# A change to a kernel

A Trainium2 kernel in raw Bass. Each change is traced through the code before it is run; then its result is given, and at the end why.

## The inputs

From the reference program:

~~~python
D_MODEL = 1024
BATCH = 1
SEQ = 128
DEPTH = 2
DEC_BATCH = 1
DEC_SEQ = 512
PAST_LEN = 128
GRID_W = 64
N_EVEN = (DEPTH + 1) // 2
N_ODD = DEPTH // 2
N_MOD = 6
RMS_EPS = 1e-6
ROPE_THETA = 10000.0
NEG_INF = -1e30
Q_BLOCK = 128
CONV_DIM = 512
CONV_W = 3
HEAD_DIM_B = 64
N_HEADS_B = 8
N_KV_B = 2
WINDOW = 128
BAND_BLOCK = 128
EVEN_IN = 3 * CONV_DIM + (N_HEADS_B + 2 * N_KV_B) * HEAD_DIM_B
EVEN_OUT = CONV_DIM + N_HEADS_B * HEAD_DIM_B
N_HEADS_C = 8
Q_LORA = 384
KV_LORA = 256
NOPE_C = 64
ROPE_C = 32
V_DIM_C = 64
MLA_SCALE = (NOPE_C + ROPE_C) ** -0.5
CHUNK = 128
N_GROUPS_D = 4
GROUP_DIM_D = 128
D_D = N_GROUPS_D * GROUP_DIM_D
ODD_IN = Q_LORA + KV_LORA + ROPE_C + 2 * D_D
ODD_OUT = N_HEADS_C * V_DIM_C + D_D
PEER_HEADS = 8
PEER_DK = 256
N_KEYS = 128
N_EXPERTS = N_KEYS * N_KEYS
PEER_TOPK = 16
PEER_BLOCK = 128
kernel_name = "hybrid_diffusion_prefix_step"
~~~

The reference program's inputs, by name, type and shape:

~~~text
x_prompt: float32 [1, 128, 1024]
x_sample: float32 [1, 512, 1024]
cache_attn_k: float32 [1, 1, 128, 2, 64]
cache_attn_v: float32 [1, 1, 128, 2, 64]
cache_mla_ckv: float32 [1, 1, 128, 256]
cache_mla_krope: float32 [1, 1, 128, 32]
c: float32 [1, 1024]
c_ctx: float32 [1024]
w_mod: float32 [2, 1024, 6144]
b_mod: float32 [2, 6144]
g_norm1: float32 [2, 1024]
g_norm2: float32 [2, 1024]
ev_w_in: float32 [1, 1024, 2304]
ev_conv_w: float32 [1, 3, 512]
ev_sink: float32 [1, 8]
ev_w_out: float32 [1, 1024, 1024]
od_w_in: float32 [1, 1024, 1696]
od_g_qnorm: float32 [1, 384]
od_w_uq: float32 [1, 384, 768]
od_g_kvnorm: float32 [1, 256]
od_w_ukv: float32 [1, 256, 1024]
od_g_sgu: float32 [1, 512]
od_w_spatial: float32 [1, 4, 128, 128]
od_b_spatial: float32 [1, 4, 128]
od_w_out: float32 [1, 1024, 1024]
peer_wq: float32 [2, 1024, 2048]
peer_subkeys: float32 [2, 8, 2, 128, 128]
peer_u: float32 [2, 16384, 1024]
peer_v: float32 [2, 16384, 1024]
g_final: float32 [1024]
~~~

## The kernel

This version passes the check below. Parts that the changes do not touch are left out, as marked.

~~~python
import concourse.bass as bass
from concourse import mybir
from contextlib import ExitStack
P = 128
D, KD = 1024, 8
NP_TOK, NL_TOK = 128, 512
T, NT = 640, 5
HALF = 320
NKEY, PICKS = 128, 128
NH = 8
EPS = 1e-6
SCALE_B, SCALE_C = 64.0 ** -0.5, 96.0 ** -0.5
SPLIT, FOUND = 8, 8
GROUP = 4
# ... lines 15 to 17 left out
    def add(layer, kind, n, made=1, size=1024, together=False):
# ... lines 19 to 41 left out
    slot, before, loads, had = [], [], [], {}
# ... lines 43 to 56 left out
def build(nc, a):
    F, R, U32, BF = mybir.dt.float32, mybir.dt.float32r, mybir.dt.uint32, mybir.dt.bfloat16
    ALU, ACT, AX = mybir.AluOpType, mybir.ActivationFunctionType, mybir.AxisListType
    ctx = ExitStack()
    with ctx:
# ... lines 62 to 65 left out
        def at(name, shape, off, dt=F):
            return nc.alloc_sbuf_tensor_at(name, shape, dt, offset=off)
# ... lines 68 to 102 left out
        sink = sb("sink", [P, NH])
# ... lines 104 to 106 left out
        ss = sb("ss", [P, 8])
        c_cols = sb("c_cols", [P, KD, 2])
        tok = sb("tok", [P, 1])
        tokens, asides = sb("tokens", [P, NT - 1]), sb("asides", [P, NT - 1])
        tmp_at = end[0]
        tmp = sb("tmp", [P, 2, T])
        rstd = sb("rstd", [P, T])
        picks = at("picks", [P, 3, NT, PICKS], tmp_at)
        a_out_at = end[0]
        a_out = sb("a_out", [P, 2, T])
        work = end[0]
        room = base + slab_bytes - work
        assert room >= 62464, room
        y = at("y", [P, KD, T], work)
        kT = at("kT", [P, 768], work + 20480)
        vt = at("vt", [P, 6, P], work + 23552)
        u_pad = at("u_pad", [P, 648], work + 26624)
        gate_c = at("gate_c", [P, T], work + 29216)
        conv = at("conv", [P, 642], work + 31776)
        s_sb = at("s_sb", [P, 4, 512], work + 36416)
        pt_sb = at("pt_sb", [P, 2, 512], work + 44608)
        vv = at("vv", [P, NT, 512], work + 20480)
        vt1 = at("vt1", [P, 6, 512], work + 20480)
        cq = at("cq", [P, 3, T], work + 32768)
        ckv = at("ckv", [P, 2, T], work + 40448)
        ckv_old = at("ckv_old", [P, 2, P], work + 45568)
        kr = at("kr", [32, T], work + 46592)
        kr_rope = at("kr_rope", [32, 2, NL_TOK], work + 49152)
        p_sb = at("p_sb", [P, 2, T], work + 46592)
        pt1 = at("pt1", [P, T], work + 51712)
        ws_t = at("ws_t", [P, 4, P], work)
        b_s = at("b_s", [1, 4, P], work + 2048)
        g_sgu = at("g_sgu", [P, 512], work + 4096)
        cq_hi = at("cq_hi", [P, 3, T], act_at, R)
        cq_lo = at("cq_lo", [P, 3, T], act_at + 7680, R)
        ckv_hi = at("ckv_hi", [P, 2, 768], act_at + 15360, R)
        ckv_lo = at("ckv_lo", [P, 2, 768], act_at + 21504, R)
        k_head = at("k_head", [96, 2, 768], act_at + 27648)
        q_head = at("q_head", [96, 2, T], act_at + 33792)
        c_all = at("c_all", [P, 2, D], work + 54272)
        w_mod = at("w_mod", [P, BY_DVE, D], act_at)
        w_mod0 = at("w_mod0", [P, FIRST_MOD - BY_DVE, D], work)
        w_mod_b = at("w_mod_b", [P, 2, D], work + 36416)
        w_mod_d = [at(f"w_mod_d{i}", [P, D], (work + 49152, tmp_at)[i]) for i in range(2)]
        w_mod_c = at("w_mod_c", [P, 3, D], work + 20480)
        w_mod_v = [at(f"w_mod_v{i}", [P, D], act_at + 32768 + 4096 * i) for i in range(2)]
        w_mod_u = at("w_mod_u", [P, 4, D], work + 16384)
        unread_u = at("unread_u", [P, 2, D], work + 32768)
        unread = at("unread", [P, D], a_out_at)
        scores = at("scores", [P, NT, 16, NKEY], work)
        subk = at("subk", [P, 16, NKEY], work + 40960)
        cand = at("cand", [P, NH, 16, 16], work + 40960)
        top_v = at("top_v", [P, 16, 16], work + 49152)
        top_i = at("top_i", [P, 16, 16], work + 50176, U32)
        top_f = at("top_f", [P, 16, 16], work + 51200)
        best = at("best", [P, NH, 16], work + 52224)
        place = at("place", [P, NH, 16], work + 52736, U32)
        part_i = at("part_i", [P, NH, 16], work + 53248, U32)
        part_f = at("part_f", [P, NH, 16], work + 53760)
        gate_v = at("gate_v", [P, NT - 1, PICKS], work + 8192)
# ... lines 167 to 173 stand in the diff
        p_los = at("p_los", [P, SPLIT, NL_TOK], act_at + 16384, R)
        found = at("found", [P, FOUND, D], work + 16384)
        total = at("total", [P, D], a_out_at)
        unread_v = at("unread_v", [P, D], tmp_at)
        where = at("where", [P, 2, PICKS], work + 45056)
        where_i = at("where_i", [P, 2, PICKS], rope_at, U32)
        pick_act = at("pick_act", [P, PICKS], rope_at + 1024)
        part_now = at("part_now", [P, 8], rope_at + 1536)
        p_out = [at("p_out0", [P, 512], mask_at), at("p_out1", [P, 512], rope_at + 2048)]
        l_out = [at(f"l_out{i}", [P, NL_TOK], a_out_at + 2048 * i) for i in range(2)]
        gate_d = [nc.dram_tensor(f"gate_d{l}", (SPOTS + NL_TOK * PICKS, 1), F, kind="Internal").ap() for l in range(2)]
        gate_rows = [t[0:SPOTS].rearrange("(c p t) o -> c p (t o)", c=NKEY, p=P) for t in gate_d]
        act_p = [nc.dram_tensor(f"act_p{l}", (NKEY * P * NP_TOK, 1), F, kind="Internal").ap() for l in range(2)]
        act_p_rows = [t.rearrange("(t e) o -> t (e o)", t=NP_TOK) for t in act_p]
        acc = [ctx.enter_context(nc.psum_tensor(f"acc{i}", [P, 2, 512], F)) for i in range(2)]
        aux = [ctx.enter_context(nc.psum_tensor(f"aux{i}", [P, 2, 512], F)) for i in range(2)]
        const_in = sem("const_in")
        const1_in, cache_in, cache1_in = sem("const1_in"), sem("cache_in"), sem("cache1_in")
        raw_in = [sem(f"raw_in{i}") for i in range(SPLIT)]
        hi_done, lo_done, slot_ready = sem("hi_done"), sem("lo_done"), sem("slot_ready")
        made = sem("made")
        taken = [sem(f"taken{i}") for i in range(2)]
        mod_in = [sem(f"mod_in{i}") for i in range(FIRST_MOD)]
        mod_b_in = [sem(f"mod_b_in{i}") for i in range(2)]
        mod_d_in = [sem(f"mod_d_in{i}") for i in range(2)]
        mod_c_in = [sem(f"mod_c_in{i}") for i in range(3)]
        x_in, ones_in, c_cols_in, c_ready = sem("x_in"), sem("ones_in"), sem("c_cols_in"), sem("c_ready")
        mod_pe_used = sem("mod_pe_used")
        mod_used, silu_ready = sem("mod_used"), sem("silu_ready")
        mod_v_in = [sem(f"mod_v_in{i}") for i in range(2)]
        mod_u_in, mod_u_used = [sem(f"mod_u_in{i}") for i in range(4)], sem("mod_u_used")
        mod_v_used, mod_v_sum, c_in = sem("mod_v_used"), sem("mod_v_sum"), sem("c_in")
        dve_step, modulated = sem("dve_step"), sem("modulated")
        sq_ready, sq_used = sem("sq_ready"), sem("sq_used")
        var_ready, rstd_ready = sem("var_ready"), sem("rstd_ready")
        h_ready, hi_ready, lo_ready = sem("h_ready"), sem("hi_ready"), sem("lo_ready")
        rope_done, rope_applied = sem("rope_done"), sem("rope_applied")
        s_done, s_read = sem("s_done"), sem("s_read")
        neg_ready, e_ready, p_ready = sem("neg_ready"), sem("e_ready"), sem("p_ready")
        pt_done, pt_ready, pv_done, pv_read = sem("pt_done"), sem("pt_ready"), sem("pv_done"), sem("pv_read")
        state_out = sem("state_out")
        mix_done, mix_read, vv_ready = sem("mix_done"), sem("mix_read"), sem("vv_ready")
        conv_ready, ss_ready, ss_inv, ss_root = sem("conv_ready"), sem("ss_ready"), sem("ss_inv"), sem("ss_root")
        lat_norm, lat_hi, lat_lo, kr_ready = sem("lat_norm"), sem("lat_hi"), sem("lat_lo"), sem("kr_ready")
        sc_done, sc_read = sem("sc_done"), sem("sc_read")
        subk_in = sem("subk_in")
        shifted, exp_done, picks_ready = sem("shifted"), sem("exp_done"), sem("picks_ready")
        zero_ready, zero_out = sem("zero_ready"), [sem(f"zero_out{l}") for l in range(2)]
        spots_ready, spots_out = sem("spots_ready"), [sem(f"spots_out{t}") for t in range(NT - 1)]
        a_st = [sem(f"a_stored{i}") for i in range(2)]
        ag_in = [sem(f"ag_in{i}") for i in range(4)]
        p_made, p_hi, p_lo = sem("p_made"), sem("p_hi"), sem("p_lo")
        v_done, v_taken, v_sum = sem("v_done"), sem("v_taken"), sem("v_sum")
        hi_v, lo_v, where_ready = sem("hi_v"), sem("lo_v"), sem("where_ready")
        found_in = [sem(f"found_in{i}") for i in range(FOUND)]
        act_in = [sem(f"act_in{i}") for i in range(2)]
        made_p, taken_p = sem("made_p"), sem("taken_p")
        p_st = [sem(f"p_stored{i}") for i in range(2)]
        part_ready, added, total_turned = sem("part_ready"), sem("added"), sem("total_turned")
        y_ready, y_out = sem("y_ready"), sem("y_out")
        block = ctx.enter_context(nc.Block())
        N_CONST, N_CONST1 = 10, 5
        MODS_U = 16
        MODS_AT = 14 * SPLIT
        MODS_LATE = 8
        MODS_B, MODS_D, MODS_C = range(16, 26), range(26, 32), range(32, 40)
# ... lines 240 to 249 stand in the diff
        UM = {l: product_at(l, "u") for l in range(2)}
        IN = {l: product_at(l, "in") for l in range(2)}
        DZV = product_at(1, "dzv")
        UKV, HEAD = product_at(1, "ukv_v"), product_at(1, "head")
        UC = {l: chunk_at(l, "u") for l in range(2)}
        VC = {l: chunk_at(l, "v") for l in range(2)}
        A_ALL = (NKEY // 2, NKEY // 2)
        BODIES = NKEY // SPLIT
        NUNIT = NT * NH
        OCTETS = PICKS // 8
        FOURS = NKEY // GROUP
        V_BANKS = [(b, h) for b in ("aux1", "aux0", "acc0", "acc1") for h in range(2)]
        ADDS = [("latent", k) for k in range(4)] + [("prompt", k) for k in range(4)] + \
               [(side, k) for k in range(4, KD) for side in ("latent", "prompt")]
        SQ = [0, 8, 16, 24, 27, 29, 37]
        CONV_FIRST, CONV_EVERY = 2, 3
        MIXED_AT = [34, 35, 36, 37, 38, 39, 40]
        UNITS0 = [(j, s, b) for j in range(4) for s in range(2) for b in range(NT)]
        def local(b):
            lo, hi = max(1, b - 1), min(4, b + 1)
            return lo + 1, hi - lo + 1
        def key_tiles(b):
            return [1] if b == 0 else [0] + [local(b)[0] + c for c in range(local(b)[1])]
        def s_bank(u):
            return aux[0][:, u % 2, :]
        def conv_done(v):
            c = CONV_FIRST + v // CONV_EVERY
            return c if v >= 0 and v % CONV_EVERY == CONV_EVERY - 1 and c < 12 else None
        def keys_of(b):
            return P if b == 0 else P + local(b)[1] * P
        def halves(t):
            return t.rearrange("p (h t) -> p h t", h=2)
        def wait(eng, s, value):
            if not isinstance(value, int) or value > 0:
                eng.wait_ge(s, value)
        def has_taken(eng, m):
            eng.wait_ge(taken[m % 2], m // 2 + 1)
        def split_by_pool(n):
            return n + 1 - SPLIT_BOTH * CHUNKS[n][0]
        def input_by_both(l, c):
            return SPLIT_BOTH * l + c - LATE + 1
        def value_by_both(l, c):
            return SPLIT_BOTH * l + NKEY - LATE + c + 1
        def last_use(n):
            layer, kind, i, size, first, past = CHUNKS[n]
            if kind == "v":
                return v_done, NKEY * layer + i + 1
            if kind == "u":
                return made_p, NKEY // GROUP * layer + i // GROUP + 1
            return made, past
        def v_bank(dt):
            name, h = V_BANKS[dt]
            return {"aux1": aux[1], "aux0": aux[0], "acc0": acc[0], "acc1": acc[1]}[name][:, h, :]
        def landing(slot, size=1024):
            return w_in[:, slot, 0:size]
        def source(n):
            layer, kind, i, size = CHUNKS[n][:4]
            if kind in ("u", "v"):
                return a[kind][layer, i]
# ... lines 309 to 320 left out
        def _(sp):
            def load_chunk(n):
                if BEFORE[n] is not None:
# ... lines 324 to 333 left out
            for l in range(2):
# ... lines 335 to 359 left out
                def load_inputs(i, u):
                    if isinstance(i, int) and i == 0:
                        sp.wait_ge(*last_use(BEFORE[UC[l] + u]))
                    else:
                        sp.wait_ge(made_p, FOURS * l + u // GROUP - 1 + 2 * i)
# ... lines 365 to 394 left out
                for u in range(GROUP):
# ... lines 396 to 401 left out
                for u in range(GROUP):
                    load_ag(u, u)
                for u in range(GROUP, SPLIT):
# ... lines 405 to 411 left out
                for u in range(GROUP, SPLIT):
# ... lines 413 to 428 left out
        def _(pool):
# ... lines 430 to 438 left out
            def split_loop(l):
                first = UC[l]
                with pool.Fori(0, LATE // SPLIT) as i:
# ... lines 442 to 495 left out
        def _(pe):
# ... lines 497 to 537 left out
            def by_token(m, tiles, width, kt=KD, hi=a_hi, lo=a_lo, weights=None, ready=None):
# ... lines 539 to 542 left out
                if ready is not None:
                    order.sort(key=lambda jk: jk[1])
                for j, k in order:
                    if ready is not None and j == 0:
# ... lines 547 to 673 left out
            def experts(l):
# ... lines 675 to 682 left out
                def prompt_steps(g, first_slot, bank):
                    if l or not (isinstance(g, int) and g < 2):
                        pe.wait_ge(taken_p, FOURS * l + g - 1)
                    w, n = slice(first_slot, first_slot + GROUP), slice(0, P)
# ... lines 687 to 694 left out
                def four_chunks(c, i, far, split, split_value):
                    for j in range(GROUP + 1):
                        if j < GROUP:
# ... lines 698 to 700 left out
                        else:
                            steps = prompt_steps(c // GROUP + far // GROUP * i, c % SPLIT, c // GROUP % 2)
# ... lines 703 to 708 left out
                def early(i):
                    for c in (0, GROUP):
                        four_chunks(c, i, SPLIT, lo_done, by_pool)
                def late(i):
                    for c in (LATE, LATE + GROUP):
# ... lines 714 to 717 left out
                with pe.Fori(1, LATE // SPLIT) as i:
                    early(i)
                with pe.Fori(0, (NKEY - LATE) // SPLIT) as i:
# ... lines 721 to 746 left out
                values(BODIES - 1, past=GROUP)
                for u in range(GROUP, SPLIT):
                    chunk_ready(BODIES - 1, u)
                for dt in range(KD):
                    for u in range(GROUP, SPLIT):
# ... lines 752 to 839 left out
            for v in range(NUNIT):
                h, b = divmod(v, NT)
                if h + 1 < NH:
# ... lines 843 to 867 left out
        def _(act):
# ... lines 869 to 937 left out
            def store_zeros(l, n):
# ... lines 939 to 941 left out
                act.dma_start(gate_rows[l][keys].rearrange("e p t -> p e t"),
                              zeros[l][:].unsqueeze(1).to_broadcast([P, NKEY // ZEROS, NL_TOK]))\
                   .then_inc(zero_out[l], 16)
            for u in range(NUNIT + 4):
# ... lines 946 to 961 left out
                if conv_done(u - 3) is not None:
# ... lines 963 to 972 left out
                    if k == 0:
                        act.wait_ge(made, OUT[0])
                    if k < 4:
                        act.wait_ge(conv_ready, k + 1)
                    act.activation(a_hi[:, k, :], y[:, k, :], ACT.Copy).then_inc(hi_ready, 1)
            def out_and_route(l):
                act.wait_ge(pv_read, NUNIT * (l + 1))
                act.dma_start(subk[:], a["subk"][l]).then_inc(subk_in, 16)
                if l == 0:
                    act.wait_ge(conv_ready, 4)
                else:
                    act.wait_ge(mix_read, NT)
                act.wait_ge(made, OUT[l])
                for k in range(0 if l else KD - 1, KD):
                    act.activation(a_hi[:, k, :], y[:, k, :], ACT.Copy).then_inc(hi_ready, 1)
                if l == 0:
                    act.wait_ge(mod_used, MODS_D.stop - (FIRST_MOD - BY_DVE))
                squares(x, complete=lambda k: has_taken(act, OUT[l] + k))
                root()
                high(2 * l + 1)
                act.wait_ge(lo_ready, KD * (3 + 3 * l))
                for i in range(16):
                    m, n = WQ[l] + i, 16 * l + i
                    if i >= 2:
                        act.wait_ge(sc_done, n - 1)
                    take(m, halves(tmp[:, i % 2, :]), feature(m))
            def experts(l):
                def activation(slot, m0, made_value, stores, taken_value, c):
                    out = l_out[slot]
                    act.wait_ge(made, made_value)
                    wait(act, a_st[slot], 16 * stores)
                    act.activation(out[:], acc[0][:, m0 % 2, :], ACT.Gelu_apprx_tanh).then_inc(taken[m0 % 2], 1)
                    act.wait_ge(taken[m0 % 2], taken_value)
                    act.dma_start(a["act_s"][l, bass.ds(c, 1), :, P:T].rearrange("o p n -> (o p) n"), out[:])\
                       .then_inc(a_st[slot], 16)
                def prompt(g, k):
                    act.wait_ge(made_p, FOURS * l + g + 1)
                    if not (isinstance(g, int) and g < 2 and l == 0):
                        act.wait_ge(p_st[k], 16 * (FOURS // 2) * l + 8 * (g - k))
                    act.activation(p_out[k][:], acc[1][:, k, :], ACT.Gelu_apprx_tanh).then_inc(taken_p, 1)
                    act.wait_ge(taken_p, FOURS * l + g + 1)
                    act.dma_start(act_p_rows[l][:, bass.ds(4 * P * g, 4 * P)], p_out[k][:]).then_inc(p_st[k], 16)
                def high_u(c, i):
                    act.wait_ge(raw_in[c % SPLIT], 16 * LOADS[UC[l] + c % SPLIT] + 16 * (c // SPLIT) + 16 * i)
                    act.activation(w_hi[:, c % SPLIT, :], landing(c % SPLIT), ACT.Copy).then_inc(hi_v, 1)
                def group(g, i, splits):
                    for j in range(GROUP):
                        c = GROUP * g + j
                        m0 = UM[l] + c
                        activation(c % 2, m0, m0 + 1 + SPLIT * i, A_ALL[c % 2] * l + c // 2 + 4 * i,
                                   m0 // 2 + 1 + 4 * i, SPLIT * i + c)
                        if splits:
                            for k in ((), (0,), (1,), (2, 3))[j]:
                                high_u(GROUP * (g + 1) + k, i)
                    prompt(g + 2 * i, g % 2)
                def exponentials(n):
                    act.wait_ge(shifted, NT * l + n + 1)
                    gate_in = picks[:, 2, ROUTED[n], :]
                    act.activation(gate_in, gate_in, ACT.Exp).then_inc(exp_done, 1)
                def bodies(first, past):
# ... lines 1033 to 1043 stand in the diff
                group(30, 0, True)
                def high_v(i, u):
                    slot = u
                    act.wait_ge(raw_in[slot], 16 * LOADS[VC[l] + u] + 16 * i)
                    act.activation(w_hi[:, slot, :], landing(slot), ACT.Copy).then_inc(hi_v, 1)
                def high_p(i, u):
                    n = NKEY * l + u + SPLIT * i
                    act.wait_ge(p_made, n + 1)
                    if isinstance(i, int) and i == 0:
                        act.wait_ge(made_p, FOURS * (l + 1))
                    else:
                        act.wait_ge(v_done, n - SPLIT + 1)
                    act.activation(p_his[:, u, :], ag[:, u % 4, 0, :], ACT.Copy).then_inc(p_hi, 1)
                for c in range(NKEY - GROUP, NKEY):
                    m0 = UM[l] + c
                    activation(c % 2, m0, m0 + 1, A_ALL[c % 2] * l + c // 2, m0 // 2 + 1, c)
                    if c in (NKEY - 3, NKEY - 2):
                        for u in range(2):
                            high_v(0, 2 * (c - NKEY + 3) + u)
                high_p(0, 0)
                prompt(FOURS - 1, 1)
                high_p(0, 1)
                for u in range(2, SPLIT):
                    if u >= 4:
                        high_v(0, u)
                    high_p(0, u)
                with act.Fori(1, BODIES) as i:
                    for u in range(SPLIT):
                        high_p(i, u)
                        high_v(i, u)
            out_and_route(0)
            experts(0)
            def x_complete(l):
                return lambda k: act.wait_ge(v_taken, 16 * l + ADDS.index(("prompt", k)) + 1)
            squares(x, complete=x_complete(0))
            for dst, name in ((perm, "perm1"), (rope, "rope1"), (ws_t, "ws_t"), (b_s, "b_s"), (g_sgu, "g_sgu")):
                act.dma_start(dst[:], a[name]).then_inc(const1_in, 16)
            root()
            for n in range(4):
                store_zeros(1, n)
            high(2)
            for i in range(3):
                m, n = DZV + i, min(2, NT - 2 * i)
                take(m, vv[:, 2 * i:2 * i + n, :], acc[m % 2][:, 0:n, :], ACT.Gelu_apprx_tanh)
            for i in (1, 2):
                has_taken(act, DZV + i)
            act.wait_ge(lo_ready, KD * 4)
            for t in range(NT):
                if t:
                    act.wait_ge(ss_ready, t)
                act.activation(rstd[:, 0:512], vv[:, t, :], ACT.Square, accum_out=ss[:, t:t + 1])\
                   .then_inc(ss_ready, 1)
            for c in range(3):
                m = IN[1] + c
                take(m, halves(cq[:, c, :]), feature(m))
            act.wait_ge(ss_inv, 1)
            act.activation(ss[:, 0:NT], ss[:, 0:NT], ACT.Sqrt).then_inc(ss_root, 1)
            for c in range(2):
                m = IN[1] + 3 + c
                take(m, halves(ckv[:, c, :]), feature(m))
# ... lines 1104 to 1148 left out
            for u in range(NUNIT + 2):
                if u >= 2:
# ... lines 1151 to 1154 left out
                    if h + 1 < NH and b in (0, 2):
# ... lines 1156 to 1176 left out
        def _(dve):
            steps = [0]
            def note(ins):
                ins.then_inc(dve_step, 1)
                steps[0] += 1
            def settle():
                dve.wait_ge(dve_step, steps[0])
            def step(ins):
                note(ins)
                settle()
# ... lines 1187 to 1205 left out
            def add_to_x(k, l, row, banks, free):
                parts = [(slice(0, P), banks[0][:, 0:P], 0), (slice(P, HALF), banks[0][:, P:HALF], 1),
                         (slice(HALF, T), banks[1][:, 0:HALF], 1)]
                for i, (cols, src, c) in enumerate(parts):
                    ins = dve.scalar_tensor_tensor(x[:, k, cols], src, mod[:, l, KD * row + k, c:c + 1],
                                                   x[:, k, cols], ALU.mult, ALU.add)
                    if i < 2:
                        note(ins)
                ins.then_inc(free, 1)
            def rotate(i, src, bank, cos_sin, mult_rows=P):
                t = rstd[0:mult_rows, 0:NL_TOK]
                dve.wait_ge(rope_done, i + 1)
                note(dve.tensor_tensor(t, bank, cos_sin[:, 1, :], ALU.mult))
# ... lines 1219 to 1229 left out
            def add_bias(l, first=0, past=48):
                step(dve.tensor_tensor(mod[:, l, first:past], mod[:, l, first:past],
                                       b_mod[:, l, first:past].unsqueeze(2).to_broadcast([P, past - first, 2]),
# ... lines 1233 to 1245 left out
            def gains(n):
                row = (1, 4)[n % 2]
                step(dve.scalar_tensor_tensor(gain[:, n], mod[:, n // 2, KD * row:KD * row + KD, :], 1.0,
                                              g_norm[:, n, :].unsqueeze(2).to_broadcast([P, KD, 2]),
# ... lines 1250 to 1268 left out
            def conv_in(j):
# ... lines 1270 to 1275 left out
                note(dve.tensor_tensor(u_pad[:, 1:129], bank[:, 0, 0:P], gate_c[:, 0:P], ALU.mult))
                note(dve.tensor_tensor(u_pad[:, 131:323], bank[:, 0, P:HALF], gate_c[:, P:HALF], ALU.mult))
# ... lines 1278 to 1285 left out
            def conv_out(j):
                has_taken(dve, IN[0] + 6 + 3 * j)
                note(dve.tensor_tensor(y[:, j, 0:P], y[:, j, 0:P], conv[:, 0:P], ALU.mult))
# ... lines 1289 to 1293 left out
            for u in range(NUNIT + 3):
# ... lines 1295 to 1304 left out
                if u < NUNIT:
# ... lines 1306 to 1311 left out
                    if b > 0:
                        note(ins)
                        skip = P * (local(b)[0] - b)
                        ins = dve.scalar_tensor_tensor(s_sb[:, u % 4, P:n], s_bank(u)[:, P:n], SCALE_B,
                                                       mask[:, skip:skip + n - P], ALU.mult, ALU.add)
                    ins.then_inc(s_read, 1)
                    dve.wait_ge(s_read, u + 1)
                    step(dve.reduce_max(st[:, 0:1], s_sb[:, u % 4, 0:n], AX.X))
                    dve.tensor_scalar(st[:, 1:2], st[:, 0:1], sink[:, hd:hd + 1], -1.0, ALU.max, ALU.mult)\
                       .then_inc(neg_ready, 1)
                for after, piece in enumerate((conv_in, conv_sum, conv_out)):
                    c = conv_done(u - 4 - after)
                    if c is not None and c % 3 == 2:
                        piece(c // 3)
                if u in D_AT:
                    i = D_AT.index(u)
                    modulate_next(MODS_D[i], w_mod_d[i % 2][:], mod_d_in[i % 2], i // 2 + 1)
            def out_and_route(l):
                s = 1 + 3 * l
                for k in range(0 if l else KD - 1, KD):
                    low_part(k, s)
                def modulate_c(i):
                    modulate_next(MODS_C[i], w_mod_c[:, i % 3, :], mod_c_in[i % 3], i // 3 + 1)
                if l == 0:
                    add_bias(0, FIRST_MOD, MODS_C.start)
                    modulate_c(0)
                    modulate_c(1)
                for k in range(KD):
                    m = OUT[l] + k
                    dve.wait_ge(made, m + 1)
                    add_to_x(k, l, 2, (acc[m % 2][:, 0, :], acc[m % 2][:, 1, :]), taken[m % 2])
                    if l == 0 and k + 2 < len(MODS_C):
                        modulate_c(k + 2)
                if l == 0:
                    add_bias(0, MODS_C.start, MODS_C.stop)
                gains(2 * l + 1)
                variance()
                normed(s + 1)
                if l == 0:
                    dve.wait_ge(zero_out[0], 16 * ZEROS)
                for i in range(16):
                    n = 16 * l + i
                    dve.wait_ge(sc_done, n + 1)
                    note(dve.tensor_copy(scores[:, 0:4, i, :],
                                         aux[n % 2][:, 0, :].rearrange("p (t k) -> p t k", t=4)))
                    dve.tensor_copy(scores[:, 4, i, :], aux[n % 2][:, 1, 0:P]).then_inc(sc_read, 1)
                dve.wait_ge(sc_read, 16 * (l + 1))
            def top16(heads, values, indices, data, spend):
                for half in range(2):
                    r = slice(8 * half, 8 * half + 8)
                    for h in range(heads):
                        note(dve.max(values[:, h, r], data(h)))
                    settle()
                    spend()
                    for h in range(heads):
                        note(dve.max_index(indices[:, h, r], values[:, h, r], data(h)))
                    settle()
                    spend()
                    if half == 0:
                        for h in range(heads):
                            note(dve.match_replace(data(h), values[:, h, r], data(h), NEG))
                        settle()
                        spend()
            def low_u(l, c):
                dve.wait_ge(hi_v, input_by_both(l, c))
                dve.tensor_tensor(w_lo[:, c % SPLIT, :], landing(c % SPLIT), w_hi[:, c % SPLIT, :].bitcast(F),
# ... lines 1378 to 1384 stand in the diff
                        lows[0] += 1
                def spend(us):
                    if spent[0] is not None:
# ... lines 1388 to 1394 stand in the diff
                    top16(16, top_v, top_i, data, lambda: spend(3.9))
                    step(dve.tensor_copy(top_f[:], top_i[:]))
                    side = [v[:].rearrange("p (h s) k -> p h s k", s=2) for v in (top_v, top_f)]
                    step(dve.tensor_tensor(cand[:], side[0][:, :, 0, :].unsqueeze(3).to_broadcast(four),
                                           side[0][:, :, 1, :].unsqueeze(2).to_broadcast(four), ALU.add))
                    spend(2.5)
                    top16(NH, best, place, lambda h: cand[:, h].rearrange("p i j -> p (i j)"), lambda: spend(3.1))
                    for s, (amount, op) in enumerate(((4, ALU.logical_shift_right), (15, ALU.bitwise_and))):
                        step(dve.tensor_scalar(part_i[:], place[:], amount, None, op))
                        step(dve.tensor_copy(part_f[:], part_i[:]))
                        step(dve.tensor_tensor(cand[:], part_f[:].unsqueeze(3).to_broadcast(four),
                                               iota[:, 0:16].unsqueeze(1).unsqueeze(1).to_broadcast(four),
                                               ALU.is_equal))
                        spend(3.1)
                        step(dve.tensor_tensor(cand[:], cand[:],
                                               side[1][:, :, s, :].unsqueeze(2).to_broadcast(four), ALU.mult))
                        step(dve.tensor_reduce(picks[:, s, t, :].rearrange("p (h k) -> p h k", h=NH), cand[:],
                                               AX.X, ALU.add))
                        spend(4.6)
                    gate = picks[:, 2, t, :].rearrange("p (h k) -> p h k", h=NH)
# ... lines 1415 to 1420 stand in the diff
                    dve.wait_ge(exp_done, NT * l + ROUTED.index(t) + 1)
                    every = picks[:, 2, t, :].rearrange("p (h k) -> p h k", h=NH)
                    sums = best[:, :, 0]
                    step(dve.tensor_reduce(sums, every, AX.X, ALU.add))
                    step(dve.reciprocal(sums, sums))
                    step(dve.tensor_tensor(every, every, sums.unsqueeze(2).to_broadcast([P, NH, 16]), ALU.mult))
                def place_gates(t):
                    share(t)
                    expert, gate, total = some[:], picks[:, 2, t, :], gate_v[:, t - 1, :]
                    note(dve.tensor_copy(total, gate))
                    note(dve.memset(repeated[:], 0.0))
                    step(dve.scalar_tensor_tensor(expert, picks[:, 1, t, :], float(P), picks[:, 0, t, :],
# ... lines 1433 to 1450 stand in the diff
                    step(dve.tensor_scalar(aside[:], iota[:], asides[:, t - 1:t], None, ALU.add))
                    step(dve.tensor_tensor(aside[:], aside[:], spot[:], ALU.subtract))
                    step(dve.tensor_tensor(aside[:], aside[:], repeated[:], ALU.mult))
                    step(dve.tensor_tensor(spot[:], spot[:], aside[:], ALU.add))
                    dve.tensor_copy(spot_i[:, t - 1, :], spot[:]).then_inc(spots_ready, 1)
# ... lines 1456 to 1466 stand in the diff
                place_gates(4)
                share(0)
                def modulate_u(t):
                    row = mod[:, 0, 40 + t] if t < MODS_LATE else mod[:, 1, t - MODS_LATE]
                    dve.wait_ge(mod_u_in[t % 4], 16 * (t // 4 + 1))
                    wait(dve, mod_u_used, t)
                    for c in range(2):
                        ins = dve.tensor_tensor_reduce(out=unread_u[:, c, :], in0=w_mod_u[:, t % 4, :],
                                                       in1=c_all[:, c, :], scale=1.0, scalar=0.0, op0=ALU.mult,
                                                       op1=ALU.add, accum_out=row[:, c:c + 1])
                    ins.then_inc(mod_u_used, 1)
                for c in range(lows[0], NKEY):
                    if l == 0 and c >= MODS_AT:
                        modulate_u(c - MODS_AT)
                    low_u(l, c)
                if l == 0:
                    for t in range(NKEY - MODS_AT, MODS_LATE + MODS_U):
                        modulate_u(t)
                    dve.wait_ge(mod_u_used, MODS_LATE + MODS_U)
                    add_bias(0, 40, 48)
                step(dve.scalar_tensor_tensor(where[:, 0, :], picks[:, 1, 0, :], float(P), picks[:, 0, 0, :],
                                              ALU.mult, ALU.add))
                step(dve.tensor_scalar(where[:, 1, :], where[:, 0, :], tok[:, 0:1], None, ALU.add))
                if l:
                    step(dve.tensor_scalar(where[:, 0, :], where[:, 0, :], float(NKEY * P), None, ALU.add))
                dve.tensor_copy(where_i[:], where[:]).then_inc(where_ready, 1)
            def experts(l):
                def form(i, k):
                    n = NKEY * l + k + SPLIT * i
                    dve.wait_ge(ag_in[k % 4], 32 * (32 * l + k // 4 + 1) + 64 * i)
                    dve.tensor_tensor(ag[:, k % 4, 0, :], ag[:, k % 4, 0, :], ag[:, k % 4, 1, :], ALU.mult)\
                       .then_inc(p_made, 1)
                def low_p(i, k):
                    n = NKEY * l + k + SPLIT * i
                    dve.wait_ge(p_hi, n + 1)
                    dve.tensor_tensor(p_los[:, k, :], ag[:, k % 4, 0, :], p_his[:, k, :].bitcast(F), ALU.subtract)\
                       .then_inc(p_lo, 1)
                def modulate_v(i, s):
                    dve.wait_ge(mod_v_in[s], 16 + 16 * i)
                    for c in range(2):
                        wait(dve, mod_v_sum, 2 * s + c + 4 * i)
                        dve.tensor_tensor_reduce(out=unread_v[:], in0=w_mod_v[s][:], in1=c_all[:, c, :], scale=1.0,
                                                 scalar=0.0, op0=ALU.mult, op1=ALU.add,
                                                 accum_out=mod_v[:, s, c:c + 1]).then_inc(mod_v_sum, 1)
                    dve.wait_ge(mod_v_sum, 2 * s + 2 + 4 * i)
                    dve.tensor_copy(mod[:, 1, bass.ds(MODS_U + s + 2 * i, 1), :], mod_v[:, s:s + 1, :])\
                       .then_inc(mod_v_used, 1)
                def low_v(i, u):
                    slot = u
                    dve.wait_ge(hi_v, value_by_both(l, u) + SPLIT * i)
                    dve.tensor_tensor(w_lo[:, slot, :], landing(slot), w_hi[:, slot, :].bitcast(F),
                                      ALU.subtract).then_inc(lo_v, 1)
                def parts(q, half):
                    dve.wait_ge(act_in[half], 64 * (OCTETS * l + 1) + 64 * q)
                    cols = slice(4 * half, 4 * half + 4)
                    dve.tensor_tensor(part_now[:, cols], pick_act[:, bass.ds(8 * q + 4 * half, 4)],
                                      picks[:, 2, 0, bass.ds(8 * q + 4 * half, 4)], ALU.mult)\
                       .then_inc(part_ready, 1)
                    dve.wait_ge(part_ready, 2 * OCTETS * l + half + 1 + 2 * q)
                def add_row(q, half, j, first=False):
# ... lines 1527 to 1536 left out
                def chunk(i, u, q=None, half=0, first=False):
# ... lines 1538 to 1540 left out
                    if q is not None:
# ... lines 1542 to 1604 left out
            for n in range(NT):
# ... lines 1606 to 1614 left out
                for src, cols in parts:
                    ins = dve.tensor_tensor(lo[:, k, cols], src, hi[:, k, cols].bitcast(F), ALU.subtract)
                    if cols.stop < parts[-1][1].stop:
                        note(ins)
# ... lines 1619 to 1621 left out
            for i in range(2):
                note(dve.tensor_copy(k_head[64:96, i, 0:P], kr[:, 0:P]))
                ins = dve.tensor_copy(k_head[64:96, i, 2 * P:768], kr[:, P:T])
                if i == 0:
                    note(ins)
# ... lines 1627 to 1631 left out
            for u in range(NUNIT + 2):
                if u >= 2:
# ... lines 1634 to 1640 left out
                    if h + 1 < NH and b == 1:
                        turn_head(h + 1)
                if u < NUNIT:
                    n, st = (P if u % NT == 0 else T), stat[:, u % 2, :]
                    dve.wait_ge(s_done, NUNIT + u + 1)
                    step(dve.reduce_max(st[:, 0:1], flat0[u % 2][:, 0:n], AX.X))
# ... lines 1647 to 1683 left out
def layout(i):
# ... lines 1685 to 1701 left out
    o["sink"] = np.broadcast_to(i["ev_sink"][0], (P, NH))
# ... lines 1703 to 1716 left out
    q = uq.reshape(3, P, NH, 96).transpose(2, 1, 0, 3).reshape(NH, P, 288)
    kv = ukv.reshape(2, P, NH, P).transpose(2, 1, 0, 3).reshape(NH, P, 256)
    o["head"] = np.concatenate([q, kv], axis=2)
    o["ukv_v"] = ukv.reshape(2, P, NH, 2, 64)[:, :, :, 1].transpose(1, 0, 2, 3).reshape(P, 1024)
# ... lines 1721 to 1741 left out
    data = layout({n: _np.asarray(v) for n, v in inputs.items()})
# ... lines 1743 to 1759 left out
~~~

## The check

Each version is built for the chip and then run in the instruction-level simulator with its race detector on. The run must end, and the outputs must be finite and agree with the reference within bounds. A version can fail by a data race, a semaphore race, a deadlock, NaN or inf, wrong values, a read of memory that it has not written, or a refusal by the build. The simulator fills memory that was never written with NaN and refuses most reads of bytes that still belong to an earlier tile.

## Change 1, to the kernel above

~~~diff
--- before.py
+++ after.py
@@ -167,7 +167,7 @@
         spot_i = at("spot_i", [P, NT - 1, PICKS], work + 10240, U32)
         spot, repeated = at("spot", [P, PICKS], work + 49152), at("repeated", [P, PICKS], work + 49664)
         aside, some = at("aside", [P, PICKS], work + 50176), at("some", [P, PICKS], work + 50688)
-        same, same_g = at("same", [P, 16 * 112], work + 40960), at("same_g", [P, 16 * 112], work + 16384)
+        same = at("same", [P, 16 * 112], work + 40960)
         zeros = [at(f"zeros{l}", [P, NL_TOK], work + (34368, 54272)[l]) for l in range(2)]
         ag = at("ag", [P, 4, 2, NL_TOK], work)
         p_his = at("p_his", [P, SPLIT, NL_TOK], act_at, R)
@@ -240,10 +240,10 @@
         B_BESIDE, D_BESIDE = range(1, 6), (8, 9, 11, 12, 14, 16)
         C_BESIDE = {25: (0, 5), 26: (5, 6), 27: (6, 7), 28: (7, 8)}
         D_AT = (4, 10, 12, 19, 21, 28)
-        LATE = 24
+        LATE = 16
         SPLIT_BOTH = NKEY - LATE + NKEY
         ROUTED = (1, 2, 3, 4, 0)
-        EXP_AT = (12, 24, 40, 56, 72)
+        EXP_AT = (8, 24, 48, 64, 80)
         ZEROS = 16
         OUT = {l: product_at(l, "out") for l in range(2)}
         WQ = {l: product_at(l, "wq") for l in range(2)}
@@ -1033,11 +1033,11 @@
                     with act.Fori(0, past - first) as i:
                         for g in (2 * first, 2 * first + 1):
                             group(g, i, True)
-                for g in range(3):
+                for g in range(EXP_AT[0] // GROUP):
                     group(g, 0, False)
                 exponentials(0)
-                for g in range(3, 6):
-                    group(g, 0, g == 5)
+                for g in range(EXP_AT[0] // GROUP, EXP_AT[1] // GROUP):
+                    group(g, 0, g + 1 >= LATE // GROUP)
                 for n in range(1, NT):
                     exponentials(n)
                     bodies(EXP_AT[n] // SPLIT, EXP_AT[n + 1] // SPLIT if n < NT - 1 else BODIES - 1)
@@ -1378,7 +1378,7 @@
                                   ALU.subtract).then_inc(lo_v, 1)
             def route(l):
                 four = [P, NH, 16, 16]
-                lows, spent = [LATE], [None]
+                lows, spent, routed = [LATE], [None], [0]
                 def lows_to(past):
                     while lows[0] < past:
                         low_u(l, lows[0])
@@ -1388,7 +1388,8 @@
                         spent[0] += us
                         while spent[0] > 5.3:
                             spent[0] -= 5.3
-                            lows_to(min(lows[0] + 1, NKEY))
+                            with_high = EXP_AT[routed[0]] + GROUP if routed[0] < NT else NKEY
+                            lows_to(min(lows[0] + 1, with_high))
                 def route_tile(t):
                     def data(h):
                         return scores[:, t, h, :]
@@ -1415,6 +1416,7 @@
                     dve.tensor_tensor(gate, best[:], best[:, :, 0:1].to_broadcast([P, NH, 16]),
                                       ALU.subtract).then_inc(shifted, 1)
                     dve.wait_ge(shifted, NT * l + ROUTED.index(t) + 1)
+                    routed[0] += 1
                     spend(0.3)
                 def share(t):
                     lows_to(EXP_AT[ROUTED.index(t)])
@@ -1433,18 +1435,19 @@
                                                   ALU.mult, ALU.add))
                     spend(1.5)
                     for h in range(1, NH):
+                        if spent[0] is None and h == NH - 1:
+                            spent[0] = 0.0
                         n = 16 * h
                         k, pairs, cost = slice(n, n + 16), [P, 16, n], 0.28 * h + 0.2
                         eq = same[:, 0:16 * n].rearrange("p (k j) -> p k j", k=16)
-                        eq_g = same_g[:, 0:16 * n].rearrange("p (k j) -> p k j", k=16)
                         step(dve.tensor_tensor(eq, expert[:, k].unsqueeze(2).to_broadcast(pairs),
                                                expert[:, 0:n].unsqueeze(1).to_broadcast(pairs), ALU.is_equal))
                         spend(cost)
-                        note(dve.tensor_tensor(eq_g, eq, gate[:, 0:n].unsqueeze(1).to_broadcast(pairs), ALU.mult))
                         step(dve.tensor_reduce(spot[:, 0:n], eq.rearrange("p k j -> p j k"), AX.X, ALU.max))
+                        step(dve.tensor_tensor(eq, eq, gate[:, 0:n].unsqueeze(1).to_broadcast(pairs), ALU.mult))
                         spend(2 * cost)
                         note(dve.tensor_tensor(repeated[:, 0:n], repeated[:, 0:n], spot[:, 0:n], ALU.max))
-                        step(dve.tensor_reduce(aside[:, 0:16], eq_g, AX.X, ALU.add))
+                        step(dve.tensor_reduce(aside[:, 0:16], eq, AX.X, ALU.add))
                         step(dve.tensor_tensor(total[:, k], total[:, k], aside[:, 0:16], ALU.add))
                         spend(cost + 0.4)
                     note(dve.tensor_scalar(spot[:], expert, float(NL_TOK), tokens[:, t - 1:t], ALU.mult, ALU.add))
@@ -1456,11 +1459,10 @@
                     dve.wait_ge(spots_ready, (NT - 1) * l + t)
                     spend(1.5)
                 route_tile(1)
+                place_gates(1)
                 route_tile(2)
-                place_gates(1)
-                spent[0] = 0.0
+                place_gates(2)
                 route_tile(3)
-                place_gates(2)
                 route_tile(4)
                 place_gates(3)
                 route_tile(0)
~~~

### Trace

1. The hunks, in order.
- `same_g` at `work + 16384` is dropped; `same` stays at `work + 40960`.
- `LATE` goes 24 to 16, and `EXP_AT` becomes (8, 24, 48, 64, 80). These feed the Pool, PE, ACT and DVE loops, `hi_v`, `lo_v` and `SPLIT_BOTH`.
- ACT: the group ranges around `exponentials(0)` and the split condition change.
- DVE `route`: a counter `routed` is added, and `spend` gets a cap `with_high`.
- `routed[0] += 1` follows the `shifted` wait in `route_tile`.
- `place_gates`: `spent` starts at h = 7; the product with `gate` is made in place in `eq`, after the max reduction.
- The order becomes route 1, place 1, route 2, place 2, route 3, route 4, place 3, route 0.

2. Which chunks does ACT split? `range(EXP_AT[0] // GROUP)` gives groups 0 and 1, unsplit. Groups 2 to 5 follow with `g + 1 >= 4`, so g = 3, 4, 5 issue `high_u` for 16..19, 20..23 and 24..27. Then `bodies(3, 6)` runs groups 6..11 and splits 28..51, `bodies(6, 8)` reaches 67, `bodies(8, 10)` reaches 83, and `bodies(10, 15)` reaches 123. `group(30, 0, True)` adds 124..127. Every chunk from 16 to 127 is split once and in order: 112 increments of `hi_v`, which is NKEY - LATE.

3. Do the counts follow? `input_by_both(0, 16)` = 16 - 16 + 1 = 1, and chunk 127 gives 112. `value_by_both(0, 0)` = 128 - 16 + 0 + 1 = 113, the next increment. `SPLIT_BOTH` = 112 + 128 = 240, so layer 1 chunk 16 waits 241, right after 112 + 128 of layer 0. `split_by_pool` subtracts the same 240. Pool's loop is `Fori(0, 2)`. PE shows `Fori(1, 2)` for early bodies and `Fori(0, 14)` for late ones: with the body 0 that the first loop's start of 1 implies, 2 + 14 = 16 bodies. The line for body 0 is left out. `LATE % SPLIT` is 0 and `LATE // GROUP % 2` is 0, as with 24, so slots and prompt banks keep their phase.

4. Can the handover from Pool to ACT and DVE overwrite a slot still read? Chunk 16 lands in slot 0. `load_inputs` waits `made_p` at `FOURS * l + u // GROUP - 1 + 2 * i`; with i = 2, u = 0 that is 3, so three prompt groups are finished, and group 2 is chunks 8..11. Chunk 8 was slot 0's user. `high_u` waits `raw_in`, and `low_u` waits `hi_v`, so both writes come behind PE's reading of chunk 8. The point of handover does not enter the waits on `made_p` and `raw_in`.

5. Can DVE wait for a split that ACT will issue only after a later `shifted`? ACT stops at `exponentials(n)` until `shifted` reaches n + 1, with splits issued below `EXP_AT[n] + GROUP`. After r routed tiles, ACT can get as far as `exponentials(r)`, so chunks below `EXP_AT[r] + 4` are reachable.
- r = 0: cap 12, `lows[0]` = 16, and `lows_to(12)` does nothing.
- r = 1: cap 28; splits before `exponentials(1)` end at 27.
- r = 2: cap 52, against 51; r = 3: 68, against 67; r = 4: 84, against 83.
- r = 5: `NKEY`.
The increment comes after the instruction that raises `shifted`, so the cap never leads the semaphore. Each split of group g + 1 depends on PE products of group g, whose lows DVE (for group 3, Pool) issued earlier in order. No cycle appears here.

6. Do the forced lows in `share` close the other direction? `share(1)` calls `lows_to(8)`: nothing, and `exponentials(0)` needs only groups 0 and 1, which Pool splits. `share(2)` calls `lows_to(24)` with r = 2; ACT needs chunks 20..23 finished before `exponentials(1)`, and those lows precede the `exp_done` wait. `share(3)` forces 48 with r = 4, `share(4)` 64 and `share(0)` 80 with r = 5. Each equals the number of chunks ACT must have consumed before that exponential.

7. How far do the lows run during routing? One route spends about 53 and one full placement about 43, in units of 5.3. From the seventh head of placement 1 onward the lows go to about 17, then 28 (the cap) without being held back by it, 36, 46, 56, 64, 74 and 82. The old schedule ended near 78. SP's loading of `w_mod_u` is in left-out lines; `MODS_AT` = 112 is where DVE first needs it, well past 82. Nothing printed makes SP hold input chunks for the gates at this point.

8. Does placing tile 1 before routing tile 2 destroy scores? `scores` has 8192 bytes per tile: tile 1 is 8192..16384, tile 2 is 16384..24576. `gate_v` is 8192..10240 and `spot_i` 10240..12288, both inside tile 1, already routed. The old `same_g` lay at 16384, on tile 2, which is why tile 2 was routed first. Without it, `same` needs 16 * 112 * 4 = 7168 bytes, 40960..48128, inside `cand`, whose last reading in `route_tile` is a settled `tensor_reduce`. Tiles 2, 3, 4 and 0 stay untouched.

9. Is the small scratch safe across the new order? `spot` and `repeated` share bytes with `top_v`; `aside` and `some` share with `top_i`. Route 2 rewrites them only after `dve.wait_ge(spots_ready, ...)`, which follows the last read of `spot`. `sums` is `best[:, :, 0]`; the subtraction that reads `best` raised `shifted` and was awaited, and the normalizing multiply in `share` is a `step`. ACT touches only `picks[:, 2, ROUTED[n], :]`, and the route order still equals `ROUTED`.

10. Is the in-place product ordered? The Trainium skill's VectorE page states that a same-engine read after write is not made safe by the DRAIN after every DVE op; here the semaphore wait in `step` orders it. The max reduction over `eq` is a `step`, so it ends before the multiply starts. The multiply is a `step` also, so the sum reduction reads finished products. The multiply's output and first input are the same pattern, each element replaced at its own address. That page says a two-tensor op has no two-port mode, so the split-half overlap hazard does not enter. The next h overwrites `eq` after the sum's `step`. The maximum is taken before the gates multiply, so `repeated` still sees 0 or 1, and `total` gets the same sums.

11. Does `spent` behave? It is `None` until h = 7 of the first placement, then 0.0, and `spend` skips `None`. `route` makes fresh lists for layer 1, with `lows` at the new 16. Neither `same_g` nor `eq_g` appears in a printed line after the change.

12. Forecast. No cycle, stale read or miscounted increment was found. The riskiest access is DVE's early `low_u` while ACT may be parked at an exponential; `with_high = EXP_AT[routed[0]] + GROUP` closes it. The new tile order is closed by removing `same_g` from tile 2's scores. What remains open is only in left-out SP, Pool and PE lines. A pass is expected.

Verdict before the run: it passes the check (chance of passing: 83 in 100).

### Result

The version passed the check. It also gave the right result on a Trainium2 chip.

## Why change 1 passed

A near version read memory that it had not written, or went out of bounds:

~~~text
RuntimeError: Attempt to read data for sbuf tensor scores_118 (id: 76) accessed memory that's potentially conflicting with
  - same_g_135 (line 67, 
~~~

From that version to this one:

~~~diff
--- before.py
+++ after.py
@@ -168,5 +168,5 @@
         spot, repeated = at("spot", [P, PICKS], work + 49152), at("repeated", [P, PICKS], work + 49664)
         aside, some = at("aside", [P, PICKS], work + 50176), at("some", [P, PICKS], work + 50688)
-        same, same_g = at("same", [P, 16 * 112], work + 40960), at("same_g", [P, 16 * 112], work + 16384)
+        same = at("same", [P, 16 * 112], work + 40960)
         zeros = [at(f"zeros{l}", [P, NL_TOK], work + (34368, 54272)[l]) for l in range(2)]
         ag = at("ag", [P, 4, 2, NL_TOK], work)
@@ -1441,13 +1441,12 @@
                         k, pairs, cost = slice(n, n + 16), [P, 16, n], 0.28 * h + 0.2
                         eq = same[:, 0:16 * n].rearrange("p (k j) -> p k j", k=16)
-                        eq_g = same_g[:, 0:16 * n].rearrange("p (k j) -> p k j", k=16)
                         step(dve.tensor_tensor(eq, expert[:, k].unsqueeze(2).to_broadcast(pairs),
                                                expert[:, 0:n].unsqueeze(1).to_broadcast(pairs), ALU.is_equal))
                         spend(cost)
-                        note(dve.tensor_tensor(eq_g, eq, gate[:, 0:n].unsqueeze(1).to_broadcast(pairs), ALU.mult))
                         step(dve.tensor_reduce(spot[:, 0:n], eq.rearrange("p k j -> p j k"), AX.X, ALU.max))
+                        step(dve.tensor_tensor(eq, eq, gate[:, 0:n].unsqueeze(1).to_broadcast(pairs), ALU.mult))
                         spend(2 * cost)
                         note(dve.tensor_tensor(repeated[:, 0:n], repeated[:, 0:n], spot[:, 0:n], ALU.max))
-                        step(dve.tensor_reduce(aside[:, 0:16], eq_g, AX.X, ALU.add))
+                        step(dve.tensor_reduce(aside[:, 0:16], eq, AX.X, ALU.add))
                         step(dve.tensor_tensor(total[:, k], total[:, k], aside[:, 0:16], ALU.add))
                         spend(cost + 0.4)
~~~

The place most easily broken is the new order: `place_gates(1)` now runs before `route_tile(2)`. Scratch for placement must therefore avoid the scores of tiles not yet routed. `scores` starts at `work` with 16 * 128 * 4 = 8192 bytes per tile, so tile 2 occupies 16384 to 24576. The old `same_g` sat at `work + 16384` with 16 * 112 * 4 = 7168 bytes, wholly inside tile 2.

The near version kept `same_g`. Its message names a read of `scores` conflicting with `same_g`; the reader is likely `route_tile(2)` after `place_gates(1)`. In the earlier kernel the same buffer was harmless because `route_tile(2)` stood before `place_gates(1)`.

Here `same = at("same", [P, 16 * 112], work + 40960)` is the only large scratch. It ends at 48128, past the scores, which end at 40960, and overlies `cand`, already consumed. The product with `gate` is made in `eq` itself, after the `ALU.max` reduction has settled and before the `ALU.add` reduction, both ordered by `step`. The rule, that bytes written under another name may not be read as `scores`, comes from the check and the message; the need for a wait between a write and a later read on the same engine comes from the Trainium skill's VectorE page.

The trace in hindsight. The forecast was right; step 8 decided it, with step 10 for the in-place product. Step 7's "the lows go to about 17, then 28 (the cap)" rests on estimated costs, not a full count, and its remark on SP rests on left-out lines. Step 3's body 0 on PE is inferred from an unprinted line. The handover counts recount correctly: 112 splits per layer, first value wait 113, layer 1 starting at 241, caps 28, 52, 68 and 84 against last splits 27, 51, 67 and 83. The pass settles the doubts about left-out SP, Pool and PE lines for this build, and the chip run gave the right result too.

To carry over. When stages that share scratch are reordered, compute the byte range of each scratch buffer against data the later stage still has to read, and when a product is moved in place, check that every reader of the old value has settled first.
